# A change to a kernel

A Trainium2 kernel in Tile for eight cores. Each change is traced through the code before it is run; then its result is given, and at the end why.

## The inputs

From the reference program:

~~~python
D_MODEL = 1024
BATCH = 1
SEQ = 2048
DEPTH = 1
CHUNK = 64
Q_BLOCK = 128
MEM_LEN = 256
EPS = 1e-6
MLA_HEADS = 4
MLA_Q_RANK = 256
MLA_KV_RANK = 128
MLA_NOPE = 64
MLA_ROPE = 32
MLA_V = 128
ROPE_THETA = 10000.0
FOX_HEADS = 4
FOX_DIM = 64
CHK_HEADS = 4
CHK_DIM = 64
CHK_LEFT = 8
BAND = (CHK_LEFT + 1) * CHUNK
REL_MAX = 128
REL_SIZE = (CHUNK - 1) + REL_MAX + 1
A_WIDTH = MLA_HEADS * MLA_V
B_WIDTH = FOX_HEADS * FOX_DIM
C_WIDTH = CHK_HEADS * CHK_DIM
MIX_WIDTH = A_WIDTH + B_WIDTH + C_WIDTH
IN_SIZES = (MLA_Q_RANK, MLA_KV_RANK, MLA_ROPE,
            B_WIDTH, B_WIDTH, B_WIDTH, FOX_HEADS,
            C_WIDTH, C_WIDTH, C_WIDTH)
IN_WIDTH = sum(IN_SIZES)
IN_SPLIT_POINTS = tuple(int(v) for v in np.cumsum(IN_SIZES)[:-1])
CROSS_HEADS = 4
CROSS_DIM = 128
CROSS_WIDTH = CROSS_HEADS * CROSS_DIM
FFN_HIDDEN = ((-(-(8 * D_MODEL) // 3) + 255) // 256) * 256
kernel_name = 'hybrid_mla_fox_chunkrel_block'
_drawn_inputs = setup_float32
def setup_float32(seed: int = 0) -> dict:
    key = jax.random.key(0)
    ks = jax.random.split(key, 24)
    def nrm(k, shape, fan_in):
        return jax.random.normal(k, shape, jnp.float32) * (fan_in ** -0.5)
    def gain(k, shape):
        return 1.0 + 0.05 * jax.random.normal(k, shape, jnp.float32)
    L = DEPTH
    return {
        'x': jax.random.normal(ks[0], (BATCH, SEQ, D_MODEL), jnp.float32),
        'mem': jax.random.normal(ks[1], (BATCH, MEM_LEN, D_MODEL), jnp.float32),
        'norm_mix': gain(ks[2], (L, D_MODEL)),
        'w_in': nrm(ks[3], (L, D_MODEL, IN_WIDTH), D_MODEL),
        'q_norm': gain(ks[4], (L, MLA_Q_RANK)),
        'w_uq': nrm(ks[5], (L, MLA_Q_RANK, MLA_HEADS * (MLA_NOPE + MLA_ROPE)), MLA_Q_RANK),
        'kv_norm': gain(ks[6], (L, MLA_KV_RANK)),
        'w_ukv': nrm(ks[7], (L, MLA_KV_RANK, MLA_HEADS * (MLA_NOPE + MLA_V)), MLA_KV_RANK),
        'f_bias': jax.random.uniform(ks[8], (L, FOX_HEADS), jnp.float32, minval=1.0, maxval=4.0),
        'rel_bias': 0.3 * jax.random.normal(ks[9], (L, CHK_HEADS, REL_SIZE), jnp.float32),
        'out_norm': gain(ks[10], (L, MIX_WIDTH)),
        'w_o': nrm(ks[11], (L, MIX_WIDTH, D_MODEL), MIX_WIDTH),
        'norm_cross': gain(ks[12], (L, D_MODEL)),
        'norm_mem': gain(ks[13], (L, D_MODEL)),
        'w_cq': nrm(ks[14], (L, D_MODEL, CROSS_WIDTH), D_MODEL),
        'w_ckv': nrm(ks[15], (L, D_MODEL, 2 * CROSS_WIDTH), D_MODEL),
        'w_co': nrm(ks[16], (L, CROSS_WIDTH, D_MODEL), CROSS_WIDTH),
        'norm_ffn': gain(ks[17], (L, D_MODEL)),
        'w_gu': nrm(ks[18], (L, D_MODEL, 2 * FFN_HIDDEN), D_MODEL),
        'w_down': nrm(ks[19], (L, FFN_HIDDEN, D_MODEL), FFN_HIDDEN),
        'final_norm': gain(ks[20], (D_MODEL,)),
    }
def setup_float32(seed=0):
    import zlib
    import numpy as np
    out = dict(_drawn_inputs(seed))
    spreads = {}
    factors = {'norm_cross': 8.0, 'norm_mem': 8.0, 'norm_ffn': 8.0}
    for name, (base, spread) in spreads.items():
        noise = np.random.default_rng([zlib.crc32(name.encode()), seed]).standard_normal(out[name].shape)
        drawn = base * np.exp(spread * noise) if base else spread * noise
        out[name] = jnp.asarray(drawn.astype(out[name].dtype))
    for name, factor in factors.items():
        out[name] = (out[name] * factor).astype(out[name].dtype)
    return out
def setup_inputs():
    return {k: jnp.asarray(v).astype(jnp.bfloat16) for k, v in setup_float32(0).items()}
~~~

## The kernel

This version passes the check below.

~~~python
from contextlib import ExitStack
import ml_dtypes
import numpy as np
import concourse.bass as bass
from concourse import mybir
from concourse.replica_groups import get_cc_xor_peer_info
F16, BF, F32 = mybir.dt.float16, mybir.dt.bfloat16, mybir.dt.float32
ACT = mybir.ActivationFunctionType
OP = mybir.AluOpType
AX = mybir.AxisListType.X
GROUPS = [list(range(8))]
EPS = 1e-6
NEG = -1.0e30
S = 2048
D = 1024
FQ, FK, FV, FL, CQ, CK, CV = 416, 672, 928, 1184, 1188, 1444, 1700
HID = 2816
NF = HID // 128
G_CROSS, G_FFN, G_OUT, G_N = 0, 8, 16, 24
def input_shard_spec():
    eight = ("core_a", "core_b", "hbm")
    return {"x": (None, eight, None), "w_ckv": (None, None, eight)}
def _constants():
    k = np.arange(128)[:, None]
    q = np.arange(128)[None, :]
    chunk_bad = (k // 64) > (q // 64)
    tok_bad = k > q
    allbad = np.ones((128, 128), bool)
    none = np.zeros((128, 128), bool)
    def pack(diag):
        m = np.stack([np.stack([diag, allbad]), np.stack([none, diag])])
        return np.where(m, NEG, 0.0).transpose(0, 2, 1, 3)
    kf = 127 - np.arange(128)[:, None]
    strips = []
    for p in range(2):
        row = []
        for u in range(6):
            d = p - 1 + u
            cd = 2 * d + q // 64 - kf // 64
            row.append(np.where((cd >= 0) & (cd <= 8), 0.0, NEG))
        strips.append(np.stack(row))
    strips = np.stack(strips).transpose(0, 2, 1, 3)
    masks = np.concatenate(
        [pack(chunk_bad).reshape(2, 128, 256), pack(tok_bad).reshape(2, 128, 256), strips.reshape(2, 128, 768)], axis=2
    ).astype(ml_dtypes.bfloat16)
    inv = 10000.0 ** (-np.arange(0, 32, 2, dtype=np.float32) / 32)
    ang = np.arange(S, dtype=np.float32)[:, None] * inv[None, :].astype(np.float32)
    c, s = np.cos(ang).T, np.sin(ang).T
    rope = np.stack([np.concatenate([c, c]), np.concatenate([-s, s])], axis=1).astype(np.float32)
    eye = np.eye(128, dtype=np.float16)
    cst = np.concatenate([eye, eye[:, ::-1]], axis=1)
    tri = (k <= q).astype(np.float32)
    return masks, np.ascontiguousarray(rope), np.ascontiguousarray(cst), tri
def kernel(tc, ins, outs):
    nc = tc.nc
    out = outs[0]
    masks_np, rope_np, cst_np, tri_np = _constants()
    masks_d = nc.inline_tensor(masks_np, name="masks_c")
    rope_d = nc.inline_tensor(rope_np, name="rope_c")
    cst_d = nc.inline_tensor(cst_np, name="cst_c")
    tri_d = nc.inline_tensor(tri_np, name="tri_c")
    sel_np = np.zeros((8, 128, 4), np.float32)
    sel_np[0::2, :, 2] = 1.0
    sel_np[1::2, :, 3] = 1.0
    sel_np[0:4, :, 0] = 1.0
    sel_np[4:8, :, 1] = 1.0
    sel_d = nc.inline_tensor(sel_np, name="sel_c")
    ext_d = nc.dram_tensor("ext_scratch", [1024], BF)
    nc.scalar.preload_act_table_set("natural_log_exp_and_others")
    es = ExitStack()
    psum = es.enter_context(tc.psum_pool(name="psum", bufs=1))
    per = es.enter_context(tc.sbuf_pool(name="per", bufs=1, side="left"))
    turn = [0]
    def pa(name):
        return psum.tile([128, 1024], F32, name=name, tag="a", bufs=2)
    def pbank(name, tag):
        return psum.tile([128, 512], F32, name=name, tag=tag, bufs=2)
    def pb(name):
        turn[0] += 1
        return pbank(name, "bc"[turn[0] % 2])
    def pt(name):
        turn[0] += 1
        return psum.tile([128, 8, 128], F16, name=name, tag="bc"[turn[0] % 2], bufs=2)
    mm = nc.tensor.matmul
    act = nc.scalar.activation
    dve, pool = nc.vector, nc.gpsimd
    wz = per.tile([128, 512], F16, name="wz")
    dve.memset(wz[:], 0.0)
    wps = psum.tile([128, 512], F32, name="wps", tag="b", bufs=2)
    def busy(n, tile_):
        for _ in range(n):
            mm(tile_[:], wz[:, 0:128], wz[:], start=True, stop=True)
    busy(13, wps)
    x_t = per.tile([128, 2, D], BF, name="x_t")
    xr = ins["x"][0].rearrange("(b p) d -> p b d", p=128)
    nc.sync.dma_start(out=x_t[:, 0, :], in_=xr[:, 0, :])
    cst = per.tile([128, 256], F16, name="cst")
    nc.scalar.dma_start(out=cst[:], in_=cst_d[:, :])
    ident, flip = cst[:, 0:128], cst[:, 128:256]
    nc.sync.dma_start(out=x_t[:, 1, :], in_=xr[:, 1, :])
    gmr = per.tile([19, 128], BF, name="gmr")
    for nm, o in (("norm_mix", 0), ("q_norm", 8), ("kv_norm", 10), ("norm_mem", 11)):
        n = ins[nm].shape[1] // 128
        nc.sync.dma_start(out=gmr[o : o + n, :], in_=ins[nm][0].rearrange("(k p) -> k p", p=128))
    stat = es.enter_context(tc.sbuf_pool(name="stat", bufs=2, side="left"))
    early = ExitStack()
    ep = early.enter_context(tc.sbuf_pool(name="early", bufs=1, side="left"))
    w_in = ep.tile([128, 8, 1956], BF, name="w_in")
    win_r = ins["w_in"][0].rearrange("(k p) n -> p k n", p=128)
    for k in range(5):
        nc.sync.dma_start(out=w_in[:, k, :], in_=win_r[:, k, :])
    pid = nc.sync.partition_id()
    par = pid % 2
    head = pid // 2
    for k in range(5, 8):
        nc.sync.dma_start(out=w_in[:, k, :], in_=win_r[:, k, :])
    mem_t = ep.tile([128, 2, D], BF, name="mem_t")
    nc.sync.dma_start(out=mem_t[:], in_=ins["mem"][0].rearrange("(b p) d -> p b d", p=128))
    rope = per.tile([128, 2, 256], F32, name="rope")
    nc.sync.dma_start(out=rope[64:96], in_=rope_d[:, :, bass.ds(pid * 256, 256)])
    fb = per.tile([128, 4], BF, name="fb")
    nc.sync.dma_start(out=fb[:], in_=ins["f_bias"][0:1, :].broadcast_to([128, 4]))
    ext = per.tile([1, 1024], BF, name="ext")
    nc.sync.dma_start(out=ext[:, 192:384], in_=ins["rel_bias"][0, bass.ds(head, 1), :])
    grow = per.tile([G_N, 128], BF, name="grow")
    dve.memset(grow[:], 0.0)
    w_ckv = ep.tile([128, 8, 128], BF, name="w_ckv")
    nc.sync.dma_start(out=w_ckv[:], in_=ins["w_ckv"][0].rearrange("(k p) n -> p k n", p=128))
    w_uq = ep.tile([128, 2, 384], BF, name="w_uq")
    nc.sync.dma_start(out=w_uq[:], in_=ins["w_uq"][0].rearrange("(k p) n -> p k n", p=128))
    w_ukv = ep.tile([128, 4, 192], BF, name="w_ukv")
    nc.sync.dma_start(out=w_ukv[:], in_=ins["w_ukv"][0].rearrange("p (h n) -> p h n", h=4))
    masks = per.tile([128, 1280], BF, name="masks")
    nc.sync.dma_start(out=masks[:], in_=masks_d[bass.ds(par, 1), :, :].rearrange("o k n -> (o k) n"))
    m_mla = masks[:, 0:256].rearrange("k (j q) -> k j q", j=2)
    m_fox = masks[:, 256:512].rearrange("k (j q) -> k j q", j=2)
    pool.tensor_scalar(ext[:, 192:384], ext[:, 192:384], 8.0, None, OP.mult)
    pool.tensor_copy(ext[:, 0:192], ext[:, 192:193].to_broadcast([1, 192]))
    pool.tensor_copy(ext[:, 384:1024], ext[:, 383:384].to_broadcast([1, 640]))
    nc.sync.dma_start(out=ext_d[:].unsqueeze(0), in_=ext[:])
    sel = per.tile([128, 4], F32, name="sel")
    nc.sync.dma_start(out=sel[:], in_=sel_d[bass.ds(pid, 1), :, :].rearrange("o k n -> (o k) n"))
    strip = per.tile([128, 6, 128], BF, name="strip")
    base = ext_d[:]
    toe = bass.AP(base.tensor, par * 128, [[1, 128], [128, 6], [1, 128]])
    nc.sync.dma_start(out=strip[:], in_=toe)
    tri = per.tile([128, 128], F32, name="tri")
    nc.sync.dma_start(out=tri[:], in_=tri_d[:, :])
    for nm, o in (("norm_cross", G_CROSS), ("norm_ffn", G_FFN)):
        n = ins[nm].shape[1] // 128
        nc.sync.dma_start(out=grow[o : o + n, :], in_=ins[nm][0].rearrange("(k p) -> k p", p=128))
    nc.sync.dma_start(out=grow[G_OUT : G_OUT + 4, :], in_=ins["out_norm"][0, 0:512].rearrange("(k p) -> k p", p=128))
    nc.sync.dma_start(out=grow[G_OUT + 4 : G_OUT + 8, 0:64], in_=ins["out_norm"][0, 512:768].rearrange("(k p) -> k p", p=64))
    nc.sync.dma_start(out=grow[G_OUT + 4 : G_OUT + 8, 64:128], in_=ins["out_norm"][0, 768:1024].rearrange("(k p) -> k p", p=64))
    eps = per.tile([128, 1], F32, name="eps")
    dve.memset(eps[:], EPS)
    one = per.tile([128, 1], F32, name="one")
    dve.memset(one[:], 1.0)
    mhalf = per.tile([128, 2], F32, name="mhalf")
    dve.memset(mhalf[:], -0.5)
    identb = per.tile([128, 128], BF, name="identb")
    dve.tensor_copy(identb[:], ident)
    ones16 = per.tile([128, 128], F16, name="ones16")
    pool.memset(ones16[:], 1.0)
    ones32 = per.tile([128, 128], F32, name="ones32")
    pool.memset(ones32[:], 1.0)
    o256 = per.tile([128, 128], BF, name="o256")
    pool.memset(o256[:], 1.0 / 256)
    o128 = per.tile([128, 128], BF, name="o128")
    pool.memset(o128[:], 1.0 / 128)
    o512 = per.tile([128, 128], BF, name="o512")
    pool.memset(o512[:], 1.0 / 512)
    obd = per.tile([128, 128], BF, name="obd")
    pool.memset(obd[:], 0.0)
    pool.memset(obd[0:64, 0:64], 1.0 / 256)
    pool.memset(obd[64:128, 64:128], 1.0 / 256)
    g = per.tile([128, G_N], F32, name="g")
    def rstd_of(ss):
        act(ss[:], ss[:], ACT.Ln, bias=eps[:], scale=1.0 / D)
        act(ss[:], ss[:], ACT.Exp, scale=-0.5)
    def rms_block(src, dst, junk, on_act=True):
        ss = stat.tile([128, 1], F32, name="ss", bufs=4)
        if on_act:
            act(junk, src, ACT.Square, accum_out=ss[:])
        else:
            dve.scalar_tensor_tensor(junk, src, 1.0, src, OP.mult, OP.mult, accum_out=ss[:])
        rstd_of(ss)
        dve.tensor_scalar(dst, src, ss[:], None, OP.mult)
    def transpose_block(src, dst, gain, b, tag=None):
        tp = psum.tile([128, 8, 128], F16, name="tp%s" % (tag or ""), tag=tag, bufs=2) if tag else pt("tp")
        for k in range(8):
            nc.tensor.transpose(tp[:, k, :], src[:, k * 128 : (k + 1) * 128], ident)
        dve.tensor_tensor(
            dst[:, 0:5, b * 128 : (b + 1) * 128],
            tp[:, 0:5, :],
            gain[:, 0:5].unsqueeze(2).to_broadcast([128, 5, 128]),
            OP.mult,
        )
        for k in range(5, 8):
            nc.scalar.mul(dst[:, k, b * 128 : (b + 1) * 128], tp[:, k, :], gain[:, k : k + 1])
    wp_es = ExitStack()
    wp = wp_es.enter_context(tc.sbuf_pool(name="wp", bufs=1, side="right"))
    w_o = wp.tile([128, 8, D], BF, name="w_o")
    at_es = ExitStack()
    at = at_es.enter_context(tc.sbuf_pool(name="attn", bufs=1, side="right"))
    rc = at.tile([128, 8, 384], F16, name="rc")
    rf = at.tile([128, 8, 384], F16, name="rf")
    rv = [at.tile([128, 8, 130], F16, name="rv%d" % b) for b in range(2)]
    rm = at.tile([128, 8, 384], F16, name="rm")
    rmv = [at.tile([128, 8, 128], F16, name="rmv%d" % b) for b in range(2)]
    for t, lo in ((rc, 64), (rf, 64), (rm, 96)):
        pool.memset(t[lo:128], 8.0)
        pool.memset(t[lo:128, :, 0:128], 0.0)
    vf = at.tile([128, 16, 128], F16, name="vf")
    vc = at.tile([128, 16, 128], F16, name="vc")
    pool.memset(vf[:, :, 64:128], 1.0)
    pool.memset(vc[:, :, 0:64], 1.0)
    sy = at.tile([128, 2, 8, 128], F16, name="sy")
    ry = at.tile([128, 2, 8, 128], F16, name="ry")
    kvr = per.tile([128, 8, 256], F16, name="kvr")
    junk = ep.tile([128, D], BF, name="junk")
    junk2 = ep.tile([128, D], BF, name="junk2")
    hn = ep.tile([128, 2, D], F16, name="hn", tag="hn")
    rms_block(x_t[:, 0, :], hn[:, 0, :], junk[:])
    rms_block(x_t[:, 1, :], hn[:, 1, :], junk2[:], on_act=False)
    gps = psum.tile([128, 64], BF, name="gps", tag="c", bufs=2)
    nc.tensor.transpose(gps[:, 0:19], gmr[:], identb[0:19, 0:19])
    gm = per.tile([128, 19], F32, name="gm")
    dve.tensor_copy(gm[:], gps[:, 0:19])
    hT = ep.tile([128, 8, 256], F16, name="hT")
    for b in range(2):
        transpose_block(hn[:, b, :], hT, gm, b)
    krp = pbank("krp", "b")
    lat = pbank("lat", "c")
    lkf = pbank("lkf", "b")
    qk = [pa("qk0"), pa("qk1")]
    starts = (FQ, FQ + 128, FK, FK + 128, CQ, CQ + 128, CK, CK + 128)
    order = (4, 5, 6, 7, 0, 1, 2, 3)
    mn = ep.tile([128, 2, D], F16, name="mn", tag="hn")
    mT = ep.tile([128, 8, 256], F16, name="mT")
    def mem_block(b):
        rms_block(mem_t[:, b, :], mn[:, b, :], (junk, junk2)[b][:], on_act=(b == 0))
        transpose_block(mn[:, b, :], mT, gm[:, 11:19], b, tag="c")
    for k in range(8):
        first, last = k == 0, k == 7
        if k >= 6:
            mem_block(k - 6)
        for t in range(2):
            mm(lat[:, t * 256 : t * 256 + 256], w_in[:, k, t * 128 : t * 128 + 128], hT[:, k, :], start=(first and t == 0), stop=last, skip_group_check=True)
        mm(lkf[:, 0:256], w_in[:, k, 256:384], hT[:, k, :], start=first, stop=last, skip_group_check=True)
        for b in range(2):
            mm(lkf[:, 256 + b * 4 : 260 + b * 4], hT[:, k, b * 128 : b * 128 + 128], w_in[:, k, FL : FL + 4], start=False, stop=last, skip_group_check=True)
        mm(krp[64:96, 0:256], w_in[:, k, 384:416], hT[:, k, :], start=first, stop=last, skip_group_check=True)
        for t in order:
            mm(
                qk[t // 4][:, (t % 4) * 256 : (t % 4 + 1) * 256],
                w_in[:, k, starts[t] : starts[t] + 128],
                hT[:, k, :],
                start=(first and t % 2 == 0),
                stop=last,
                skip_group_check=True,
            )
    wrot = ep.tile([128, 8, 32], BF, name="wrot")
    pool.tensor_copy(wrot[:, :, 0:16], w_in[:, :, 400:416])
    pool.tensor_copy(wrot[:, :, 16:32], w_in[:, :, 384:400])
    uqr = ep.tile([128, 8, 32], BF, name="uqr")
    uqv = w_uq[:].rearrange("p k (h n) -> p (k h) n", h=4)
    pool.tensor_copy(uqr[:, :, 0:16], uqv[:, :, 80:96])
    pool.tensor_copy(uqr[:, :, 16:32], uqv[:, :, 64:80])
    ukn = ep.tile([128, 4, 64], BF, name="ukn")
    pool.tensor_copy(ukn[:], w_ukv[:, :, 0:64])
    pool.tensor_tensor(
        strip[:], strip[:], masks[:, 512:1280].rearrange("k (u q) -> k u q", u=6), OP.add
    )
    lsq = ep.tile([128, 3, 256], BF, name="lsq")
    act(lsq[:, 0:2], lat[:].rearrange("p (t n) -> p t n", t=2), ACT.Square)
    act(lsq[:, 2], lkf[:, 0:256], ACT.Square)
    z = ep.tile([128, 2, 4], F32, name="z")
    dve.tensor_tensor(
        z[:], lkf[:, 256:264].rearrange("t (b h) -> t b h", b=2), fb[:].unsqueeze(1).to_broadcast([128, 2, 4]), OP.add
    )
    za = ep.tile([128, 2, 4], F32, name="za")
    act(za[:], z[:], ACT.Abs)
    act(za[:], za[:], ACT.Exp, scale=-1.0)
    act(za[:], za[:], ACT.Ln, bias=one[:])
    dve.tensor_scalar(z[:], z[:], 0.0, None, OP.min)
    dve.tensor_tensor(z[:], z[:], za[:], OP.subtract)
    zhi = ep.tile([128, 2, 4], F16, name="zhi")
    dve.tensor_copy(zhi[:], z[:])
    dve.tensor_tensor(z[:], z[:], zhi[:], OP.subtract)
    for k in range(8):
        mm(krp[64:96, 256:512], wrot[:, k, :], hT[:, k, :], start=False, stop=(k == 7), skip_group_check=True)
    mkv = pbank("mkv", "c")
    for k in range(8):
        mm(mkv[:, 0:256], w_ckv[:, k, :], mT[:, k, :], start=(k == 0), stop=(k == 7))
    for b in range(2):
        for k in range(8):
            mm(mkv[:, 256 + b * 128 : 384 + b * 128], mT[:, k, b * 128 : b * 128 + 128], w_ckv[:, k, :], start=(k == 0), stop=(k == 7))
    mk1 = ep.tile([128, 256], F32, name="mk1")
    smk = ep.tile([128, 256], F16, name="smk")
    nc.scalar.mul(mk1[:], mkv[:, 0:256], sel[:, 0:1])
    dve.scalar_tensor_tensor(smk[:], mkv[:, 256:512], sel[:, 1:2], mk1[:], OP.mult, OP.add)
    sc = ep.tile([128, 8, 384], F16, name="sc")
    sf = ep.tile([128, 8, 384], F16, name="sf")
    sv = [ep.tile([128, 8, 130], F16, name="sv%d" % b) for b in range(2)]
    def evac_v(b, v):
        cp = (nc.scalar.copy, dve.tensor_copy)[b]
        for br in range(2):
            src = v[:, br * 256 : br * 256 + 256].rearrange("t (h d) -> t h d", h=4)
            cp(
                sv[b][:, :, br * 64 : br * 64 + 64].rearrange("t (h p) d -> t h p d", p=2),
                src.unsqueeze(2).to_broadcast([128, 4, 2, 64]),
            )
    def proj_v(b, v):
        for k in range(8):
            lh = hT[:, k, b * 128 : (b + 1) * 128]
            mm(v[:, 0:256], lh, w_in[:, k, FV : FV + 256], start=(k == 0), stop=(k == 7), skip_group_check=True)
            mm(v[:, 256:512], lh, w_in[:, k, CV : CV + 256], start=False, stop=(k == 7), skip_group_check=True)
    def evac_qk(br, dst, cp):
        for hp in range(2):
            for zz in range(2):
                h = 2 * hp + zz
                src = qk[br][zz * 64 : zz * 64 + 64, hp * 256 : hp * 256 + 256]
                cp(dst[0:64, 2 * h : 2 * h + 2, 0:128], src.rearrange("d (p t) -> d p t", p=2))
                src = qk[br][zz * 64 : zz * 64 + 64, 512 + hp * 256 : 512 + hp * 256 + 256]
                cp(dst[0:64, 2 * h : 2 * h + 2, 128:384], src.unsqueeze(1).to_broadcast([64, 2, 256]))
    kt = ep.tile([128, 2, 256], F32, name="kt")
    v0 = pbank("v0", "c")
    proj_v(0, v0)
    dve.tensor_tensor(kt[64:96], krp[64:96, :].rearrange("d (r t) -> d r t", r=2), rope[64:96], OP.mult)
    evac_qk(1, sc, dve.tensor_copy)
    lss = pbank("lss", "b")
    mm(lss[:, 0:256], o256[:], lsq[:, 0, :], start=True, stop=False)
    mm(lss[:, 0:256], o256[:], lsq[:, 1, :], start=False, stop=True)
    mm(lss[:, 256:512], o128[:], lsq[:, 2, :], start=True, stop=True)
    lr = ep.tile([128, 512], F32, name="lr")
    act(lr[:], lss[:], ACT.Ln, bias=eps[:])
    act(lr[:], lr[:], ACT.Exp, scale=-0.5)
    cn = ep.tile([128, 3, 256], F16, name="cn")
    for t in range(3):
        dve.scalar_tensor_tensor(
            cn[:, t, :], (lat[:, t * 256 : t * 256 + 256] if t < 2 else lkf[:, 0:256]), gm[:, 8 + t : 9 + t],
            lr[:, (t // 2) * 256 : (t // 2) * 256 + 256], OP.mult, OP.mult,
        )
    v1 = pbank("v1", "c")
    proj_v(1, v1)
    evac_qk(0, sf, nc.scalar.copy)
    for b in range(2):
        cp = (nc.scalar.copy, dve.tensor_copy)[b]
        for w, src in ((0, zhi), (1, z)):
            cp(sv[b][:, :, 128 + w : 129 + w].rearrange("t (h p) o -> t h p o", p=2), src[:, b, :].unsqueeze(2).unsqueeze(3).to_broadcast([128, 4, 2, 1]))
    evac_v(0, v0)
    evac_v(1, v1)
    A2A = "R P S F -> S P R F"
    def all_to_all(pairs):
        with tc.collective(replica_groups=GROUPS, shared_outs=[d for d, _ in pairs], sems=len(pairs)) as cc:
            inc_ = [cc.remote_dma_broadcast_einops(d, s_, remote_sem=cc.sems[j], rearrange=A2A) for j, (d, s_) in enumerate(pairs)]
            for j, (d, _) in enumerate(pairs):
                cc.wait_inc(cc.sems[j], inc_[j], acquire=[d])
    all_to_all([(rc[0:64], sc[0:64]), (rf[0:64], sf[0:64]), (rv[0][:], sv[0][:]), (rv[1][:], sv[1][:])])
    sm = ep.tile([128, 8, 384], F16, name="sm")
    smv = [ep.tile([128, 8, 128], F16, name="smv%d" % b) for b in range(2)]
    cosb = rope[64:96, 0, :]
    sinb = rope[64:96, 1, :]
    uq = pa("uq")
    ur = pa("ur")
    for h in range(4):
        for k in range(2):
            mm(uq[0:96, h * 256 : h * 256 + 256], w_uq[:, k, h * 96 : h * 96 + 96], cn[:, k, :], start=(k == 0), stop=(k == 1))
    for h in range(4):
        for k in range(2):
            mm(ur[64:96, h * 256 : h * 256 + 256], uqr[:, k * 4 + h, :], cn[:, k, :], start=(k == 0), stop=(k == 1))
    for gp in range(2):
        kn = pb("kn")
        mm(kn[:, 0:256], ukn[:, 2 * gp : 2 * gp + 2, :].rearrange("p h n -> p (h n)"), cn[:, 2, :], start=True, stop=True)
        for zz in range(2):
            h = 2 * gp + zz
            nc.scalar.copy(
                sm[0:64, 2 * h : 2 * h + 2, 128:384],
                kn[zz * 64 : zz * 64 + 64, 0:256].unsqueeze(1).to_broadcast([64, 2, 256]),
            )
    nc.scalar.copy(sm[0:64, :, 0:128], uq[0:64, :].rearrange("d (s t) -> d s t", s=8))
    qt = ep.tile([128, 4, 256], F32, name="qt")
    q2 = ep.tile([128, 4, 256], F32, name="q2")
    dve.tensor_tensor(qt[64:96], uq[64:96, :].rearrange("d (h t) -> d h t", h=4), cosb.unsqueeze(1).to_broadcast([32, 4, 256]), OP.mult)
    dve.tensor_tensor(q2[64:96], ur[64:96, :].rearrange("d (h t) -> d h t", h=4), sinb.unsqueeze(1).to_broadcast([32, 4, 256]), OP.mult)
    pool.tensor_tensor(kt[64:96, 0, :], kt[64:96, 0, :], kt[64:96, 1, :], OP.add)
    pool.tensor_copy(sm[64:96, :, 128:384], kt[64:96, 0, :].unsqueeze(1).to_broadcast([32, 8, 256]))
    dve.tensor_tensor(
        sm[64:96, :, 0:128], qt[64:96].rearrange("d h (p t) -> d (h p) t", p=2), q2[64:96].rearrange("d h (p t) -> d (h p) t", p=2), OP.add
    )
    for b in range(2):
        mv = pb("mv")
        mm(mv[:], cn[:, 2, b * 128 : b * 128 + 128], w_ukv[:, :, 64:192], start=True, stop=True)
        src = mv[:].rearrange("t (h d) -> t h d", h=4)
        (nc.scalar.copy, dve.tensor_copy)[b](
            smv[b][:].rearrange("t (h p) d -> t h p d", p=2), src.unsqueeze(2).to_broadcast([128, 4, 2, 128])
        )
    all_to_all([(rm[0:96], sm[0:96]), (rmv[0][:], smv[0][:]), (rmv[1][:], smv[1][:])])
    with tc.collective(replica_groups=GROUPS, shared_outs=[kvr[:]], sems=1) as cc:
        i0 = cc.remote_dma_broadcast_einops(kvr[:], smk[:], remote_sem=cc.sems[0], repeat="R p f -> S p R f")
        cc.wait_inc(cc.sems[0], i0, acquire=[kvr[:]])
    nc.sync.dma_start(out=w_o[:, 0:4, :], in_=ins["w_o"][0, 0:512].rearrange("(k p) n -> p k n", p=128))
    nc.sync.dma_start(out=w_o[0:64, 4:8, :], in_=ins["w_o"][0, 512:768].rearrange("(k p) n -> p k n", p=64))
    nc.sync.dma_start(out=w_o[64:128, 4:8, :], in_=ins["w_o"][0, 768:1024].rearrange("(k p) n -> p k n", p=64))
    early.close()
    la = es.enter_context(tc.sbuf_pool(name="late", bufs=1, side="left"))
    x1 = la.tile([128, 2, D], F32, name="x1")
    w_dn = la.tile([128, NF, D], BF, name="w_dn")
    w_cq = la.tile([128, 8, 512], BF, name="w_cq")
    yn = la.tile([128, 8, 256], F16, name="yn")
    fT = la.tile([128, 8, 256], F16, name="fT")
    w_co = la.tile([128, 4, D], BF, name="w_co")
    gu_es = ExitStack()
    gu = gu_es.enter_context(tc.sbuf_pool(name="gu", bufs=4, side="left"))
    wdn_r = ins["w_down"][0].rearrange("(f p) n -> p f n", p=128)
    wgu_r = ins["w_gu"][0].rearrange("(k p) (s n) -> p k s n", p=128, s=2)
    def load_gu(c):
        wg = gu.tile([128, 8, 2, 256], BF, name="wg")
        for s_ in range(2):
            nc.sync.dma_start(out=wg[:, :, s_, :], in_=wgu_r[:, :, s_, c * 256 : c * 256 + 256])
        return wg
    nc.sync.dma_start(out=w_cq[:], in_=ins["w_cq"][0].rearrange("(k p) n -> p k n", p=128))
    nc.sync.dma_start(out=w_co[:], in_=ins["w_co"][0].rearrange("(k p) n -> p k n", p=128))
    wgs = [load_gu(c) for c in range(4)]
    pp = at_es.enter_context(tc.sbuf_pool(name="pp", bufs=3, side="right"))
    DEN_LO, DEN_HI = 2.0 ** -7, 2.0 ** 15
    cqv, ckv = rc[:, :, 0:128], rc[:, :, 128:384]
    fqv, fkv = rf[:, :, 0:128], rf[:, :, 128:384]
    mqv, mkv_ = rm[:, :, 0:128], rm[:, :, 128:384]
    def p_tile(redo):
        return pp.tile([128, 2, 512], F16, name="pr" if redo else "p", tag="pr" if redo else "p", bufs=1 if redo else 3)
    def acc_tile(redo):
        return pbank("acc", "c" if redo else "b")
    def shift_rows(src, mx):
        m8 = at.tile([128, 8], F32, name="m8")
        dve.tensor_reduce(m8[:], mx[:], AX, OP.max, negate=True)
        l16 = at.tile([128, 8], F16, name="l16")
        dve.tensor_scalar(l16[:], m8[:], 0.125, None, OP.mult)
        t = pa("mrow")
        for i in range(8):
            mm(t[96:97, i * 128 : i * 128 + 128], l16[:, i : i + 1], ident, start=True, stop=True)
        dve.tensor_copy(src[96:97], t[96:97, :].rearrange("o (i t) -> o i t", i=8))
    def row_max(qv, kv, name, first, bias):
        mx = at.tile([128, 8, 2], F32, name=name)
        dve.memset(mx[:], NEG)
        for i in range(8):
            for s_, r0 in enumerate(range(first(i), i + 1, 4)):
                n = min(4, i + 1 - r0)
                t = pa("mxs")
                for r in range(0, n, 2):
                    w = min(2, n - r)
                    mm(t[:, r * 256 : (r + w) * 256], qv[:, i, :], kv[:, r0 + r : r0 + r + w, :], start=True, stop=True)
                for c in range(2 * n):
                    lh, rh = bias(i, 2 * r0 + c)
                    if lh is not None:
                        mm(t[:, c * 128 : c * 128 + 128], lh, rh, start=False, stop=True, skip_group_check=True)
                dve.tensor_reduce(mx[:, i, s_ : s_ + 1], t[:, 0 : n * 256], AX, OP.max)
        return mx
    def causal_main(qv, kv, mask, scale, pv, finish, redo=False):
        steps = []
        for hf in range(2):
            na = 4 * hf + 4
            hold = {}
            for a in range(na):
                i0 = max(a, 4 * hf)
                n = 4 * hf + 4 - i0
                off = (i0 - 4 * hf) * 128
                def scores(a=a, i0=i0, n=n, hf=hf, hold=hold):
                    t = pa("st").rearrange("k (j q) -> k j q", j=2)
                    for jj in range(2):
                        mm(t[:, jj, 0 : n * 128], kv[:, a, jj * 128 : jj * 128 + 128], qv[:, i0 : i0 + n, :], start=True, stop=True)
                        if a >= 4 * hf:
                            mm(t[:, jj, 0:128], ident, mask[:, jj, :], start=False, stop=True, skip_group_check=True)
                    p = p_tile(redo)
                    act(p[:, :, 0 : n * 128], t[:, :, 0 : n * 128], ACT.Exp, scale=scale)
                    hold[a] = p
                def values(a=a, n=n, off=off, na=na, hf=hf, hold=hold):
                    if a == 0:
                        hold["acc"] = [acc_tile(redo) for _ in pv(0, 0)]
                    p = hold.pop(a)
                    for jj in range(2):
                        for o, lh in zip(hold["acc"], pv(a, jj)):
                            mm(o[:, off : off + n * 128], lh, p[:, jj, 0 : n * 128], start=(a == 0 and jj == 0), stop=(a == na - 1 and jj == 1), skip_group_check=True)
                    if a == na - 1:
                        finish(hf, hold["acc"])
                steps.append((scores, values))
        return steps
    strip_v = strip[:].rearrange("k (t w) q -> k w t q", w=2)
    def chunk_main(finish, redo=False):
        cacc = {}
        def step(a):
            n = min(3, 8 - a)
            hold = {}
            def scores():
                t = pa("st").rearrange("k (j q) -> k j q", j=2)
                for jj in range(2):
                    mm(t[:, jj, 0 : n * 128], ckv[:, a, jj * 128 : jj * 128 + 128], cqv[:, a : a + n, :], start=True, stop=False)
                    mm(t[:, jj, 0 : n * 128], flip, strip_v[:, 1 - jj, 0:n, :], start=False, stop=True)
                p = p_tile(redo)
                act(p[:, :, 0 : n * 128], t[:, :, 0 : n * 128], ACT.Exp, scale=0.125)
                hold["p"] = p
            def values():
                for bk in range(2):
                    if a == (0, 2)[bk]:
                        cacc[bk] = acc_tile(redo)
                p = hold["p"]
                for jj in range(2):
                    for bk in range(2):
                        lo, hi = max(a, 4 * bk), min(a + n, 4 * bk + 4)
                        if lo >= hi:
                            continue
                        mm(
                            cacc[bk][:, (lo - 4 * bk) * 128 : (hi - 4 * bk) * 128],
                            vc[:, 2 * a + jj, :],
                            p[:, jj, (lo - a) * 128 : (hi - a) * 128],
                            start=(jj == 0 and a == (0, 2)[bk]),
                            stop=(jj == 1 and a == (3, 7)[bk]),
                            skip_group_check=True,
                        )
                for bk in range(2):
                    if a == (3, 7)[bk]:
                        finish(bk, [cacc[bk]])
            return scores, values
        return [step(a) for a in range(8)]
    def finisher(part, vlo, rows, check=None, redo=False):
        def f(hf, acc):
            o, den = acc[0], acc[-1]
            dlo = 0 if len(acc) == 2 else 64 - vlo
            rec = pp.tile([128, 512], F32, name="rec", tag="rec", bufs=2)
            act(rec[dlo : dlo + rows, :], den[dlo : dlo + rows, :], ACT.Ln)
            act(rec[vlo : vlo + rows, :], rec[dlo : dlo + rows, :], ACT.Exp, scale=-1.0)
            if check is not None:
                dve.tensor_reduce(check[0][0:1, hf : hf + 1], den[dlo : dlo + 1, :], AX, OP.max)
                dve.tensor_reduce(check[1][0:1, hf : hf + 1], den[dlo : dlo + 1, :], AX, OP.min)
            dve.tensor_tensor(
                sy[vlo : vlo + rows, part, hf * 4 : hf * 4 + 4, :],
                o[vlo : vlo + rows, :].rearrange("d (i t) -> d i t", i=4),
                rec[vlo : vlo + rows, :].rearrange("d (i t) -> d i t", i=4),
                OP.mult,
            )
        return f
    def out_of_range(hi_lo, name):
        m = at.tile([1, 2], F32, name=name + "m")
        dve.tensor_reduce(m[:, 0:1], hi_lo[0][:], AX, OP.max)
        dve.tensor_reduce(m[:, 1:2], hi_lo[1][:], AX, OP.min)
        ok = at.tile([1, 2], F32, name=name + "ok")
        dve.tensor_scalar(ok[:, 0:1], m[:, 0:1], DEN_HI, None, OP.is_le)
        dve.tensor_scalar(ok[:, 1:2], m[:, 1:2], DEN_LO, None, OP.is_ge)
        bad = at.tile([1, 1], mybir.dt.int32, name=name + "bad")
        dve.tensor_tensor(ok[:, 0:1], ok[:, 0:1], ok[:, 1:2], OP.mult)
        dve.tensor_scalar(bad[:], ok[:, 0:1], 0.5, None, OP.is_lt)
        return nc.values_load(bad[0:1, 0:1], min_val=0, max_val=1)
    gps2 = psum.tile([128, 64], BF, name="gps2", tag="c", bufs=2)
    nc.tensor.transpose(gps2[:, 0:G_N], grow[:], identb[0:G_N, 0:G_N])
    dve.tensor_copy(g[:], gps2[:, 0:G_N])
    lf = at.tile([128, 16], F32, name="lf")
    for b in range(2):
        dve.tensor_tensor(lf[:, b::2], rv[b][:, :, 128], rv[b][:, :, 129], OP.add)
    inc = at.tile([128, 16], F32, name="inc")
    pre = at.tile([128, 16], F32, name="pre")
    dve.memset(pre[:], 0.0)
    dve.tensor_tensor_scan(inc[:], ones32[:, 0:16], lf[:], 0.0, OP.mult, OP.add)
    dve.tensor_copy(pre[:, 1:16], inc[:, 0:15])
    cps = pbank("cps", "c")
    mm(cps[:, 0:16], tri[:], lf[:], start=True, stop=False)
    mm(cps[:, 0:16], ones32[:], pre[:], start=False, stop=True)
    krow = at.tile([128, 16, 4], F16, name="krow")
    qrow = at.tile([128, 8, 4], F16, name="qrow")
    cum = at.tile([128, 16], F32, name="cum")
    cq = at.tile([128, 8], F32, name="cq")
    hi32 = at.tile([128, 16], F32, name="hi32")
    pool.memset(krow[:], 8.0)
    pool.memset(qrow[:], 8.0)
    dve.tensor_copy(cum[:], cps[:, 0:16])
    dve.tensor_scalar(krow[:, :, 1], cum[:], -1.0, None, OP.mult)
    dve.tensor_tensor(hi32[:], cum[:], krow[:, :, 1], OP.add)
    dve.tensor_scalar(krow[:, :, 2], hi32[:], -1.0, None, OP.mult)
    dve.tensor_scalar(cq[:], cum[:, 0::2], sel[:, 2:3], None, OP.mult)
    dve.scalar_tensor_tensor(cq[:], cum[:, 1::2], sel[:, 3:4], cq[:], OP.mult, OP.add)
    dve.tensor_copy(qrow[:, :, 0], cq[:])
    dve.tensor_tensor(qrow[:, :, 3], cq[:], qrow[:, :, 0], OP.subtract)
    for r in range(0, 8, 2):
        t = pbank("crt", "c")
        for j in range(4):
            mm(t[64:68, j * 128 : j * 128 + 128], krow[:, 2 * r + j, :], ident, start=True, stop=True)
        (dve.tensor_copy if r % 4 else nc.scalar.copy)(rf[64:68, r : r + 2, 128:384], t[64:68, :].rearrange("o (r t) -> o r t", r=2))
    for r in range(0, 8, 4):
        t = pbank("crt", "c")
        for j in range(4):
            mm(t[64:68, j * 128 : j * 128 + 128], qrow[:, r + j, :], ident, start=True, stop=True)
        (dve.tensor_copy if r % 8 else nc.scalar.copy)(rf[64:68, r : r + 4, 0:128], t[64:68, :].rearrange("o (r t) -> o r t", r=4))
    for b in range(2):
        pool.tensor_copy(vc[:, b::2, 64:128], rv[b][:, :, 64:128])
    for b in range(2):
        pool.tensor_copy(vf[:, b::2, 0:64], rv[b][:, :, 0:64])
    def range_tiles(n, name):
        return at.tile([1, n], F32, name=name + "hi"), at.tile([1, n], F32, name=name + "lo")
    rng = range_tiles(6, "den_")
    fox_v = lambda a, jj: [vf[:, 2 * a + jj, :]]
    mla_v = lambda a, jj: [rmv[jj][:, a, :], ones16[:]]
    MSC = 96.0 ** -0.5
    steps = chunk_main(finisher(0, 64, 64, [t[:, 0:2] for t in rng]))
    steps += causal_main(fqv, fkv, m_fox, 0.125, fox_v, finisher(0, 0, 64, [t[:, 2:4] for t in rng]))
    steps += causal_main(mqv, mkv_, m_mla, MSC, mla_v, finisher(1, 0, 128, [t[:, 4:6] for t in rng]))
    def run(todo):
        todo[0][0]()
        for j in range(len(todo)):
            if j + 1 < len(todo):
                todo[j + 1][0]()
            todo[j][1]()
    def diag_bias(mask):
        return lambda i, c: (mask[:, c - 2 * i, :], ident) if c >= 2 * i else (None, None)
    run(steps)
    with tc.high_priority():
        redo = out_of_range(rng, "den")
    with tc.If(redo > 0):
        shift_rows(cqv, row_max(cqv, ckv, "mx", lambda i: max(0, i - 2), lambda i, c: (strip[:, 2 * i + 1 - c, :], flip)))
        run(chunk_main(finisher(0, 64, 64, redo=True), redo=True))
        shift_rows(fqv, row_max(fqv, fkv, "mx", lambda i: 0, diag_bias(m_fox)))
        run(causal_main(fqv, fkv, m_fox, 0.125, fox_v, finisher(0, 0, 64, redo=True), redo=True))
        shift_rows(mqv, row_max(mqv, mkv_, "mx", lambda i: 0, diag_bias(m_mla)))
        run(causal_main(mqv, mkv_, m_mla, MSC, mla_v, finisher(1, 0, 128, redo=True), redo=True))
    all_to_all([(ry[:, part], sy[:, part]) for part in range(2)])
    for lo in range(0, NF, 4):
        hi = min(lo + 4, NF)
        pool.tensor_copy(w_dn[0:1, lo:hi, 0:1], ry[0:1, 1, 0, 0 : hi - lo].unsqueeze(2))
        nc.sync.dma_start(out=w_dn[:, lo:hi, :], in_=wdn_r[:, lo:hi, :])
    yg = sy
    ysq = at.tile([128, 2, 8, 128], BF, name="ysq")
    yr = at.tile([128, 2, 2, 128], F32, name="yr")
    yss = pbank("yss", "c")
    for b in range(2):
        for part in range(2):
            src, sq = ry[:, part, b::2, :], ysq[:, part, b::2, :]
            if part == 0:
                act(sq, src, ACT.Square)
            else:
                dve.tensor_tensor(sq, src, src, OP.mult)
        for part in range(2):
            o = b * 256 + part * 128
            for h in range(4):
                mm(yss[:, o : o + 128], (o512 if part else obd)[:], ysq[:, part, 2 * h + b, :], start=(h == 0), stop=(h == 3))
        act(yr[:, b], yss[:, b * 256 : b * 256 + 256].rearrange("d (s t) -> d s t", s=2), ACT.Ln, bias=eps[:])
        act(yr[:, b], yr[:, b], ACT.Exp, scale=-0.5)
    for b in range(2):
        for part in range(2):
            for h in range(4):
                kk = (0 if part else 4) + h
                dve.tensor_scalar(yg[:, part, 2 * h + b, :], ry[:, part, 2 * h + b, :], g[:, G_OUT + kk : G_OUT + kk + 1], None, OP.mult)
    for b in range(2):
        for part in range(2):
            kk = 0 if part else 4
            dve.tensor_tensor(
                yn[:, kk : kk + 4, b * 128 : b * 128 + 128], yg[:, part, b::2, :],
                yr[:, b, part].unsqueeze(1).to_broadcast([128, 4, 128]), OP.mult,
            )
    at_es.close()
    cr_es = ExitStack()
    cr = cr_es.enter_context(tc.sbuf_pool(name="cross", bufs=1, side="right"))
    cj = [cr.tile([128, D], BF, name="cj%d" % b) for b in range(2)]
    hc = [cr.tile([128, D], F16, name="hc%d" % b) for b in range(2)]
    hcT = cr.tile([128, 8, 256], F16, name="hcT")
    qc = [cr.tile([128, 4, 128], F16, name="qc%d" % b) for b in range(2)]
    pc = [cr.tile([128, 4, 256], F16, name="pc%d" % b) for b in range(2)]
    pT = [cr.tile([128, 8, 128], F16, name="pT%d" % b) for b in range(2)]
    oT = [cr.tile([128, 4, 128], F16, name="oT%d" % b) for b in range(2)]
    def add_norm(b, t, resid):
        ss = stat.tile([128, 3], F32, name="ss3", bufs=4)
        for n in range(2):
            c = slice(n * 512, n * 512 + 512)
            dve.tensor_tensor(x1[:, b, c], t[:, c], resid[:, b, c], OP.add)
            act(cj[b][:, c], x1[:, b, c], ACT.Square, accum_out=ss[:, n : n + 1])
        dve.tensor_tensor(ss[:, 2:3], ss[:, 0:1], ss[:, 1:2], OP.add)
        rstd_of(ss[:, 2:3])
        dve.tensor_scalar(hc[b][:, 0:512], x1[:, b, 0:512], ss[:, 2:3], None, OP.mult)
        nc.scalar.mul(hc[b][:, 512:1024], x1[:, b, 512:1024], ss[:, 2:3])
    def stage_o(b):
        xo = pa("xo")
        for n in range(2):
            for kk in (4, 5, 6, 7, 0, 1, 2, 3):
                mm(
                    xo[:, n * 512 : n * 512 + 512], yn[:, kk, b * 128 : b * 128 + 128], w_o[:, kk, n * 512 : n * 512 + 512],
                    start=(kk == 4), stop=(kk == 3),
                )
        add_norm(b, xo, x_t)
    def stage_q(b):
        transpose_block(hc[b], hcT, g[:, G_CROSS : G_CROSS + 8], b)
        t = pb("qcp")
        for h in range(4):
            for k in range(8):
                mm(t[:, h * 128 : h * 128 + 128], w_cq[:, k, h * 128 : h * 128 + 128], hcT[:, k, b * 128 : b * 128 + 128], start=(k == 0), stop=(k == 7))
        (nc.scalar.copy if b % 2 else dve.tensor_copy)(qc[b][:], t[:].rearrange("p (h t) -> p h t", h=4))
    def stage_s(b):
        t = pa("csc")
        for h in range(4):
            mm(t[:, h * 256 : h * 256 + 256], qc[b][:, h, :], kvr[:, h, :], start=True, stop=True)
        mxx = stat.tile([128, 4], F32, name="mxx")
        sums = stat.tile([128, 4], F32, name="sums")
        for hp in range(2):
            h2 = slice(2 * hp, 2 * hp + 2)
            dve.tensor_reduce(mxx[:, h2], t[:, hp * 512 : hp * 512 + 512].rearrange("q (h m) -> q h m", h=2), AX, OP.max, negate=True)
            dve.tensor_scalar(mxx[:, h2], mxx[:, h2], 128.0 ** -0.5, None, OP.mult)
            for h in range(2 * hp, 2 * hp + 2):
                act(pc[b][:, h, :], t[:, h * 256 : h * 256 + 256], ACT.Exp, bias=mxx[:, h : h + 1], scale=128.0 ** -0.5, accum_out=sums[:, h : h + 1])
            dve.reciprocal(sums[:, h2], sums[:, h2])
            for h in range(2 * hp, 2 * hp + 2):
                dve.tensor_scalar(pc[b][:, h, :], pc[b][:, h, :], sums[:, h : h + 1], None, OP.mult)
    def stage_v(b):
        tp = pt("ctp")
        for hm in range(8):
            nc.tensor.transpose(tp[:, hm, :], pc[b][:, hm // 2, (hm % 2) * 128 : (hm % 2) * 128 + 128], ident)
        dve.tensor_copy(pT[b][:, 0:4], tp[:, 0:4])
        nc.scalar.copy(pT[b][:, 4:8], tp[:, 4:8])
        t = pb("cov")
        for h in range(4):
            for mb in range(2):
                mm(t[:, h * 128 : h * 128 + 128], kvr[:, 4 + h, mb * 128 : mb * 128 + 128], pT[b][:, 2 * h + mb, :], start=(mb == 0), stop=(mb == 1))
        (nc.scalar.copy if b % 2 else dve.tensor_copy)(oT[b][:], t[:].rearrange("p (h t) -> p h t", h=4))
        t = pa("xc")
        for n in range(2):
            for h in range(4):
                mm(t[:, n * 512 : n * 512 + 512], oT[b][:, h, :], w_co[:, h, n * 512 : n * 512 + 512], start=(h == 0), stop=(h == 3))
        add_norm(b, t, x1)
    def stage_f(b):
        transpose_block(hc[b], fT, g[:, G_FFN : G_FFN + 8], b, tag="a")
    for stage in (stage_o, stage_q, stage_s, stage_v):
        for b in range(2):
            stage(b)
    stage_f(0)
    ff = cr_es.enter_context(tc.sbuf_pool(name="ffn", bufs=1, side="right"))
    aT = ff.tile([128, NF, 256], BF, name="aT")
    fin = ff.tile([128, D], BF, name="fin")
    pool.dma_start(out=fin[:], in_=ins["final_norm"][:].unsqueeze(0).broadcast_to([128, D]))
    sl = cr_es.enter_context(tc.sbuf_pool(name="sil", bufs=3, side="right"))
    def gate_up(t, f, lo, hi, first):
        wg = wgs[f // 2]
        for s_ in range(2):
            for k in range(8):
                mm(
                    t[:, s_ * 256 + lo : s_ * 256 + hi], wg[:, k, s_, (f % 2) * 128 : (f % 2) * 128 + 128], fT[:, k, lo:hi],
                    start=(first and s_ == 0 and k == 0), stop=(k == 7), skip_group_check=True,
                )
    def silu_mul(t, f):
        si = sl.tile([128, 256], F32, name="si")
        act(si[:], t[:, 0:256], ACT.Silu)
        dve.tensor_tensor(aT[:, f, :], si[:], t[:, 256:512], OP.mult)
    split = [pb("gup") for f in range(4)]
    for f in range(4):
        gate_up(split[f], f, 0, 128, True)
    stage_f(1)
    for f in range(NF):
        if f < 4:
            t = split[f]
            gate_up(t, f, 128, 256, False)
        else:
            t = pb("gup")
            gate_up(t, f, 0, 256, True)
        silu_mul(t, f)
        if f % 2 and f // 2 + 4 < NF // 2:
            wgs.append(load_gu(f // 2 + 4))
    gu_es.close()
    tl = es.enter_context(tc.sbuf_pool(name="tail", bufs=1, side="left"))
    ro = [tl.tile([128, 8, D], BF, name="ro%d" % b) for b in range(2)]
    ov = out[0].rearrange("(r b p) d -> b p r d", r=8, b=2)
    pieces = ([(0, 1024)], [(0, 512), (512, 1024)])
    def gather(cc, b, so):
        sems = cc.sems[b : b + len(pieces[b])]
        for arm in tc.SwitchCoreId([mybir.EngineType.Pool], n=256):
            rank = arm.logical % 8
            to = {r: get_cc_xor_peer_info(arm.logical - rank + r, r, node_id_4=arm.node_id_4) for r in range(1, 8)}
            if rank == 0 and b == 0:
                cc.wait_entry_barrier(synchronizes=[])
            for sem, (lo, hi) in zip(sems, pieces[b]):
                if rank:
                    cc.remote_dma(
                        ro[b][:, rank, lo:hi], so[:, lo:hi], remote_sem=sem,
                        pid=to[rank].peer_pid, routing_id=to[rank].peer_routing_id, dma_engine_mask=to[rank].peer_dma_mask,
                    )
                else:
                    cc.wait_inc(sem, sum(bin(t.peer_dma_mask).count("1") for t in to.values()), acquire=[ro[b][:, :, lo:hi]])
        for lo, hi in pieces[b]:
            nc.sync.dma_start(out=ov[b][:, 0, lo:hi], in_=so[:, lo:hi])
            nc.sync.dma_start(out=ov[b][:, 1:8, lo:hi], in_=ro[b][:, 1:8, lo:hi])
    for b in range(2):
        dve.memset(ro[b][:], 0.0)
    with tc.collective(replica_groups=GROUPS, shared_outs=[ro[0][:], ro[1][:]], sems=3) as cc:
        for b in range(2):
            t = [pbank("dn%d" % n, "bc"[n]) for n in range(2)]
            fj = tl.tile([128, 2, 512], BF, name="fj%d" % b)
            ss = stat.tile([128, 3], F32, name="fss")
            for n in range(2):
                for f in range(NF):
                    mm(t[n][:], aT[:, f, b * 128 : b * 128 + 128], w_dn[:, f, n * 512 : n * 512 + 512], start=(f == 0), stop=(f == NF - 1))
                xh = x1[:, b, n * 512 : n * 512 + 512]
                dve.tensor_tensor(xh, t[n][:], xh, OP.add)
                act(fj[:, n], xh, ACT.Square, accum_out=ss[:, n : n + 1])
            dve.tensor_tensor(ss[:, 2:3], ss[:, 0:1], ss[:, 1:2], OP.add)
            dve.tensor_scalar(ss[:, 2:3], ss[:, 2:3], 1.0 / D, EPS, OP.mult, OP.add)
            pool.tensor_tensor(ss[:, 2:3], ss[:, 2:3], mhalf[:, 0:1], OP.pow)
            so = tl.tile([128, D], BF, name="so%d" % b)
            for n in range(2):
                c = slice(n * 512, n * 512 + 512)
                dve.scalar_tensor_tensor(so[:, c], x1[:, b, c], ss[:, 2:3], fin[:, c], OP.mult, OP.mult)
            gather(cc, b, so)
    cr_es.close()
    wp_es.close()
    es.close()
~~~

## The check

Each version is built for the chip and then run in the instruction-level simulator with its race detector on. The run must end, and the outputs must be finite and agree with the reference within bounds. A version can fail by a data race, a semaphore race, a deadlock, NaN or inf, wrong values, a read of memory that it has not written, or a refusal by the build. The simulator fills memory that was never written with NaN and refuses most reads of bytes that still belong to an earlier tile. Tile gives a tile its slot at its first write; tiles of one tag take their slots in the order in which the code first writes them, while other ready work may be reordered; a deadlock over slots is found when the kernel is built. The race detector takes semaphore waits and drains, with what follows from them, as order. Queue order serves between TensorE's matmuls and transposes, except in the row-tile case below; on another engine it does not order a compute instruction's write after an earlier compute instruction's read, whatever the distance. It also counts as data races, when nothing orders them, two engines on one PSUM bank and 32-partition quadrant, reads included; two matmuls from different row tiles of one tiling mode into one bank and quadrant; and two Pool instructions in which different Q7 cores both read or both write the same 16 partitions, the cores being counted from each operand's start partition. A wait on an engine's compute instruction covers its earlier compute instructions. Most reads of SBUF or PSUM bytes last written under another tensor's name are refused, padding included.

## Change 1, to the kernel above

~~~diff
--- before.py
+++ after.py
@@ -81,6 +81,10 @@
     def pt(name):
         turn[0] += 1
         return psum.tile([128, 8, 128], F16, name=name, tag="bc"[turn[0] % 2], bufs=2)
+    def behind(later, earlier):
+        tc.add_manual_dep(
+            later.ins, earlier.ins.name, mybir.DependencyInfo(mybir.DependencyClass.NoSync, mybir.DependencyReason.DATA), reason="issue order"
+        )
     mm = nc.tensor.matmul
     act = nc.scalar.activation
     dve, pool = nc.vector, nc.gpsimd
@@ -793,7 +797,9 @@
                 for f in range(NF):
                     mm(t[n][:], aT[:, f, b * 128 : b * 128 + 128], w_dn[:, f, n * 512 : n * 512 + 512], start=(f == 0), stop=(f == NF - 1))
                 xh = x1[:, b, n * 512 : n * 512 + 512]
-                dve.tensor_tensor(xh, t[n][:], xh, OP.add)
+                added = dve.tensor_tensor(xh, t[n][:], xh, OP.add)
+            if b and not n:
+                behind(added, scaled)
                 act(fj[:, n], xh, ACT.Square, accum_out=ss[:, n : n + 1])
             dve.tensor_tensor(ss[:, 2:3], ss[:, 0:1], ss[:, 1:2], OP.add)
             dve.tensor_scalar(ss[:, 2:3], ss[:, 2:3], 1.0 / D, EPS, OP.mult, OP.add)
@@ -801,7 +807,7 @@
             so = tl.tile([128, D], BF, name="so%d" % b)
             for n in range(2):
                 c = slice(n * 512, n * 512 + 512)
-                dve.scalar_tensor_tensor(so[:, c], x1[:, b, c], ss[:, 2:3], fin[:, c], OP.mult, OP.mult)
+                scaled = dve.scalar_tensor_tensor(so[:, c], x1[:, b, c], ss[:, 2:3], fin[:, c], OP.mult, OP.mult)
             gather(cc, b, so)
     cr_es.close()
     wp_es.close()
~~~

### Trace

1. The hunks, in order.
   - Hunk 1 adds `behind(later, earlier)`, a wrapper over `tc.add_manual_dep` with a NoSync edge. It allocates nothing.
   - Hunk 2 binds the residual add to `added`. It also inserts `if b and not n:` and `behind(added, scaled)` between that add and the line `act(fj[:, n], xh, ACT.Square, accum_out=ss[:, n : n + 1])`. It touches `x1`, `t[n]` (tags b and c), `fj` and `ss` (name "fss", pool `stat`, two buffers).
   - Hunk 3 binds the final scaling to `scaled`. Its operands `so`, `x1`, `ss` and `fin` are unchanged.

2. Hunk 1: `behind` reads `later.ins` and `earlier.ins.name` only when called. The definition emits no instruction. Whether its edge is sound depends on whether a call is ever made, which step 4 settles.

3. Hunk 2, nesting by columns. `for n in range(2):` stands at 12 spaces. `for f`, `xh = ...` and `added = ...` stand at 16. `if b and not n:` stands at 12, so it ends the `n` loop. `behind(...)` and the unchanged `act(...)` line stand at 16, so both are now the body of the `if`. The next line, `dve.tensor_tensor(ss[:, 2:3], ss[:, 0:1], ss[:, 1:2], OP.add)`, stands at 12 and is unconditional.

4. The loop by hand.
   - b=0, n=0: 22 matmuls into `t[0]`, then the add into `x1[:, 0, 0:512]`.
   - b=0, n=1: 22 matmuls into `t[1]`, then the add into `x1[:, 0, 512:1024]`.
   - After the loop n is 1 and b is 0, so `b and not n` is false. Neither `behind` nor `act` is traced.
   - b=1: the same two trips. After them n is 1, so `not n` is False and the body is skipped again.

   Python leaves `n` at its last value, and no trip of the outer loop evaluates the condition with n=0. The manual edge is never added, so its argument order and any cycle through it have no bearing. `scaled` is never read before assignment, because the call is unreachable.

5. What went with the skipped body: the two Square activations per b, four in all. Each wrote `fj[:, n]` and, through `accum_out`, `ss[:, n : n + 1]`. `fj` has no reader anywhere in the code, so losing its write alone harms no value. The waits that went with the activations include those on `x1` and those leading from ScalarE to the later read of `ss`. The adds into `x1` still have the final scaling as a later reader, a dependency Tile tracks.

6. Does any other line write `ss[:, 0:1]` or `ss[:, 1:2]` of this tile? `ss = stat.tile([128, 3], F32, name="fss")` makes a new tile on each b. The lines naming it afterwards are the sum into `ss[:, 2:3]`, the `dve.tensor_scalar` on `ss[:, 2:3]`, the `pool.tensor_tensor` with `OP.pow` on `ss[:, 2:3]`, and the scaling that reads `ss[:, 2:3]`. All the writes go to column 2. There is no memset of the tile. The earlier "ss3" and "ss" tiles bear other names and hence other tags, so their sums cannot count as writes of "fss".

   Columns 0 and 1 are therefore read with no writer, by the first instruction that uses the tile, already at b=0. The bytes were either never written or belong to something else. The suspicion is followed to a failure.

7. Could the value still come out harmlessly? `ss[:, 2:3]` feeds the power of -0.5 and then every element of `so`, on all 128 partitions. Never-written memory holds NaN in the simulator, so the read would poison the output if it were let through. The read of unwritten columns comes before any NaN in `so`, `ro` or `out`.

8. Hunk 3: binding `scaled` changes no operand, engine or order. `gather(cc, b, so)` follows as before, with the same three semaphores and pieces. The collective is not altered, so no wait loses its increment there.

9. PSUM: `t = [pbank("dn%d" % n, "bc"[n]) ...]` keeps its tags and two buffers. Each tile is still read by the VectorE add after its group stops. Dropping the activation removes no reader of PSUM, since it read `x1` in SBUF. No bank conflict is introduced.

10. Weighing. One fault is certain on every schedule: the sum at b=0 reads `ss[:, 0:1]` and `ss[:, 1:2]`, which no instruction writes, because the dedented `if` swallowed the Square line and its test is false after the loop. NaN downstream would be a consequence of that read. The forecast is a refused read of unwritten memory, whether found when the tile's first access is traced or when the sum runs.

Verdict before the run: it reads memory that it has not written, or goes out of bounds (chance of passing: 2 in 100).

### Result

The version read memory that it had not written, or went out of bounds.

~~~text
concourse.bass_interp.WorkerFailure: Worker process crashed during simulation: 2 (exit code 1), 3 (exit code 1), 5 (exit code 1), 6 (exit code 1), 7 (exit code 1), 8 (exit code 1)
Worker 2 raised RuntimeError: Attempt to read data for sbuf tensor fss_2597 (id: 243) accessed memory that's uninitialized
(The other workers' errors are in this exception's `raised`, and on stderr.)
~~~

## Trying a fix

Steps 3 to 6 found this fault: the refused `fss_2597` is the tile named "fss", whose columns 0 and 1 the sum reads. The `if` must move inside the `n` loop, leaving the Square at loop level; that also makes the edge reachable at `b` = 1, `n` = 0.

~~~diff
--- before.py
+++ after.py
@@ -799,6 +799,6 @@
                 xh = x1[:, b, n * 512 : n * 512 + 512]
                 added = dve.tensor_tensor(xh, t[n][:], xh, OP.add)
-            if b and not n:
-                behind(added, scaled)
+                if b and not n:
+                    behind(added, scaled)
                 act(fj[:, n], xh, ACT.Square, accum_out=ss[:, n : n + 1])
             dve.tensor_tensor(ss[:, 2:3], ss[:, 0:1], ss[:, 1:2], OP.add)
~~~

Both Squares run again for each b, so columns 0 and 1 are written before the sum. The new risk is the edge, now really added once: the b=1 add goes behind the last b=0 scaling. Both are VectorE instructions, the scaling is traced first and depends on nothing of b=1, so no cycle arises. No tile or semaphore is added. What remains is the `.ins` handle and an edge whose ends stand on either side of the Pool switch. Chance of passing: 90 in 100.

The patched version passed the check.

The run confirms that the four Squares are back and that the edge, now traced once, builds and simulates; the patched version was not run on a chip. This cures the fault and keeps the whole change. The first `b` = 1 add can no longer be issued ahead of the last `b` = 0 scaling, which the change intended. "must move inside" is too strong: keeping the first add's handle and testing after the loop would also do.

## Why change 1 failed

The rule that decides the case is Python's block structure: the column of an inserted `if` ends the inner loop and takes the deeper lines below it as its body. Before the change nothing stood between the add and the Square, so each trip of the `n` loop wrote its own column of `ss`, and both columns had a writer for each `b`. A chip would be harmed too, though not run: the code computes no sum of squares, so the scale of every element of `so` comes from leftover bytes.

The trace in hindsight. Steps 3, 4 and 6 decided it, and they hold: the dedent, the value of `n` after the loop, and the absence of another writer of columns 0 and 1. The result settles the doubt left in step 10 about when the refusal comes: the build finished and the read was refused during simulation. Step 4 set the edge's argument order and any cycle aside because the edge was never added; the patched version adds it and passes. The failing run could not test step 7's NaN, since the read was refused first.

To carry over. When a statement is inserted inside a Python loop that emits instructions, compare its column with the unchanged lines below it, and check which of those lines still run and whether every column read later still has a writer.
